# A change to a kernel

A Trainium2 kernel in Tile. Each change is traced through the code before it is run; then its result is given, and at the end why.

## The inputs

From the reference program:

~~~python
D_MODEL = 1024
BATCH = 1
SEQ = 256
DEPTH = 1
MOBA_HEADS = 8
MOBA_HEAD_DIM = 64
MOBA_BLOCK = 256
MOBA_TOPK = 3
MOBA_Q_CHUNK = 64
DIFF_HEADS = 4
DIFF_HEAD_DIM = 64
ATTN_Q_BLOCK = 128
ROPE_THETA = 10000.0
N_GROUPS = 4
EXPERTS_PER_GROUP = 8
N_EXPERTS = N_GROUPS * EXPERTS_PER_GROUP
EXPERT_TOPK = 2
D_EXPERT = 512
NORM_EPS = 1e-6
NEG_INF = -1e30
MOBA_WIDTH = MOBA_HEADS * MOBA_HEAD_DIM
DIFF_QK_WIDTH = DIFF_HEADS * 2 * DIFF_HEAD_DIM
DIFF_V_WIDTH = DIFF_HEADS * 2 * DIFF_HEAD_DIM
_SEGMENTS = (MOBA_WIDTH, MOBA_WIDTH, MOBA_WIDTH, DIFF_QK_WIDTH, DIFF_QK_WIDTH, DIFF_V_WIDTH, D_MODEL, D_MODEL)
IN_WIDTH = sum(_SEGMENTS)
IN_SPLITS = tuple(int(s) for s in np.cumsum(_SEGMENTS)[:-1])
kernel_name = 'hybrid_moba_diffattn_hmoe_adaln'
_drawn_inputs = setup_inputs
def setup_inputs(seed: int = 0) -> dict:
    key = jax.random.key(seed)
    ks = jax.random.split(key, 24)
    D = D_MODEL
    def nrm(k, shape, scale):
        return jax.random.normal(k, shape, jnp.float32) * scale
    return {
        'x': nrm(ks[0], (BATCH, SEQ, D), 1.0),
        'c': nrm(ks[1], (BATCH, D), 1.0),
        'w_ada': nrm(ks[2], (DEPTH, D, 6 * D), 0.5 * D ** -0.5),
        'b_ada': nrm(ks[3], (DEPTH, 6 * D), 0.02),
        'norm1_g': 1.0 + nrm(ks[4], (DEPTH, D), 0.02),
        'w_in': nrm(ks[5], (DEPTH, D, IN_WIDTH), D ** -0.5),
        'lambda_q1': nrm(ks[6], (DEPTH, DIFF_HEAD_DIM), 0.1),
        'lambda_k1': nrm(ks[7], (DEPTH, DIFF_HEAD_DIM), 0.1),
        'lambda_q2': nrm(ks[8], (DEPTH, DIFF_HEAD_DIM), 0.1),
        'lambda_k2': nrm(ks[9], (DEPTH, DIFF_HEAD_DIM), 0.1),
        'diff_subln_g': 1.0 + nrm(ks[10], (DEPTH, 2 * DIFF_HEAD_DIM), 0.02),
        'w_proj_moba': nrm(ks[11], (DEPTH, MOBA_WIDTH, D), MOBA_WIDTH ** -0.5),
        'w_proj_diff': nrm(ks[12], (DEPTH, DIFF_V_WIDTH, D), DIFF_V_WIDTH ** -0.5),
        'w_out': nrm(ks[13], (DEPTH, D, D), D ** -0.5),
        'norm2_g': 1.0 + nrm(ks[14], (DEPTH, D), 0.02),
        'w_group': nrm(ks[15], (DEPTH, D, N_GROUPS), D ** -0.5),
        'b_group': nrm(ks[16], (DEPTH, N_GROUPS), 0.01),
        'w_expert': nrm(ks[17], (DEPTH, D, N_EXPERTS), D ** -0.5),
        'b_expert': nrm(ks[18], (DEPTH, N_EXPERTS), 0.01),
        'w_gate': nrm(ks[19], (DEPTH, N_EXPERTS, D, D_EXPERT), D ** -0.5),
        'w_up': nrm(ks[20], (DEPTH, N_EXPERTS, D, D_EXPERT), D ** -0.5),
        'w_down': nrm(ks[21], (DEPTH, N_EXPERTS, D_EXPERT, D), D_EXPERT ** -0.5),
        'final_g': 1.0 + nrm(ks[22], (D,), 0.02),
    }
def setup_inputs(seed=0):
    import zlib
    import numpy as np
    out = dict(_drawn_inputs(seed))
    spreads = {}
    factors = {'b_ada': 2.98,
     'norm1_g': 7.835,
     'lambda_q1': 64.0,
     'lambda_k1': 5.392,
     'lambda_q2': 4.232,
     'lambda_k2': 8.0,
     'diff_subln_g': 8.0,
     'norm2_g': 5.443,
     'b_group': 8.0,
     'b_expert': 8.0,
     'final_g': 8.065}
    for name, (base, spread) in spreads.items():
        noise = np.random.default_rng([zlib.crc32(name.encode()), seed]).standard_normal(out[name].shape)
        drawn = base * np.exp(spread * noise) if base else spread * noise
        out[name] = jnp.asarray(drawn.astype(out[name].dtype))
    for name, factor in factors.items():
        out[name] = (out[name] * factor).astype(out[name].dtype)
    return out
~~~

## The kernel

This version passes the check below. Parts that the changes do not touch are left out, as marked.

~~~python
from contextlib import ExitStack
import numpy as np
import concourse.bass as bass
import concourse.tile as tile
from concourse import mybir
from concourse.bass import ds
from concourse._compat import with_exitstack
F32 = mybir.dt.float32
F32R = mybir.dt.float32r
BF = mybir.dt.bfloat16
I32 = mybir.dt.int32
U32 = mybir.dt.uint32
AF = mybir.ActivationFunctionType
OP = mybir.AluOpType
AX = mybir.AxisListType
PSUM = bass.MemoryType.PSUM
D = 1024
S = 256
KC = 8
NE = 32
FE = 512
EPS = 1e-6
NEG = -1e30
LAM_INIT = 0.8 - 0.6 * 1.0
SMALL = 5
SLOT = 8192
# ... lines 27 to 33 stand in the diff
PLACES = {"x": 25, "xH": 24, "xL": 23, "xn": 22, "xT": 21, "hT": 20, "wsp0": 14,
          "wsp": 20, "qk": 19, "rope": 18, "omf": 17, "g1b0": 17.5, "g1b1": 17.75, "cs": 13, "mask": 13 + 1 / 8,
          "p": 13 + 2 / 8, "v": 12, "part": 12.5, "pt": 26, "vrow": 26 + 1 / 8, "wrow": 26 + 9 / 16, "brow": 26 + 10 / 16,
          "sig0": 13, "sig1": 18, "omh": 26, "part1": 26.5, "mH": 24, "mL": 23, "x2T": 17, "hid": 26, "hq": 26 + 1 / 8,
          "rows": 26 + 2 / 8}
R_N1, R_B, R_N = 0, 8, 56
R_F, R_N2, R_SUB, R_LAM, R_M = 0, 8, 16, 17, 21
def constants():
    inv = (np.float32(1.0) / (np.float32(10000.0) ** (np.arange(0, 64, 2, dtype=np.float32) / np.float32(64)))).astype(np.float32)
    ang = np.arange(S, dtype=np.float32)[:, None] * inv[None, :]
    cos = np.cos(ang).astype(np.float32)
    sin = np.sin(ang).astype(np.float32)
    c = np.concatenate([cos, cos, -sin, sin], axis=1)
    return np.ascontiguousarray(c.reshape(2, 128, 2, 64).transpose(1, 0, 2, 3))
class Arena:
    def __init__(self, nc, size):
        self.nc = nc
        self.base = (nc.sbuf_base + 31) // 32 * 32
        nc.alloc_sbuf_tensor("arena", [128, self.base - nc.sbuf_base + size], mybir.dt.uint8)
        self.free = [(0, size)]
        self.n = 0
    def at(self, off, shape, dt, name):
        self.n += 1
        cols = int(np.prod(shape))
        t = self.nc.alloc_sbuf_tensor_at(f"{name}_{self.n}", [128, cols], dt, offset=self.base + off).ap()
        if len(shape) > 1:
            names = "abcde"[:len(shape)]
            t = t.rearrange(f"p ({' '.join(names)}) -> p {' '.join(names)}", **dict(zip(names[1:], shape[1:])))
        return t
    def get(self, size, high=False):
        best = None
        for i, (o, n) in enumerate(self.free):
# ... lines 66 to 93 left out
def tile_block(ctx: ExitStack, tc: tile.TileContext, d, out):
    nc = tc.nc
    sp, ve, sc, te, gp = nc.sync, nc.vector, nc.scalar, nc.tensor, nc.gpsimd
    ctx.enter_context(tc.manual_schedule(engines={mybir.EngineType.SP}))
    ar = Arena(nc, int(NSLOT * SLOT))
    cp = ctx.enter_context(tc.tile_pool(name="cp", bufs=1))
# ... lines 100 to 103 left out
    def rt(shape, name, dt=F32):
        return cp.tile([128] + shape, dt, name=name, bufs=1)
    def wk(name):
        return psw.tile([128, 512], F32, tag="wk", name=name)
    def v3(ap, k):
        return ap.rearrange("p (k n) -> p k n", k=k)
    def kp(ap):
        return ap.rearrange("(k p) n -> p k n", p=128)
    def pk(ap):
        return ap.rearrange("(p k) n -> p k n", p=128)
    held = {}
    def room(name, size):
        if name not in held:
            held[name] = ar.take(int(PLACES[name] * SLOT), size) if name in PLACES else ar.get(size, True)
            assert held[name] is not None, (name, ar.free)
    def big(name, shape, dt=F32):
        room(name, 4 * int(np.prod(shape)))
        return ar.at(held[name][0], shape, dt, name)
# ... lines 122 to 124 left out
    def drop(name):
        ar.put(held.pop(name))
    def cut(name, size):
        o, n = held[name]
        held[name] = (o, n - size)
        ar.put((o + n - size, size))
    class Turn:
        def __init__(self, name, size, bufs):
            self.name, self.size, self.bufs, self.i = name, size, bufs, 0
            room(name, size * bufs)
        def new(self, shape, dt=F32, name=None):
# ... lines 136 to 142 stand in the diff
            order.extend((kind, n, h) for h in range(2))
    order.extend([("adc", 1, 0), ("adc", 0, 0)])
    for q in range(4):
        order.extend([("winq", 1, q), ("winq", 0, q)])
        if q < 3:
            order.extend([("adc", 1, q + 1), ("adc", 0, q + 1)])
        order.append(("winq", 2, q))
    for w, aa in UNITS:
# ... lines 151 to 155 left out
    for kind, e in [(kind, e) for e in range(NE - 2) for kind in ("gu", "dn")] + \
            [("gu", NE - 2), ("gu", NE - 1), ("dn", NE - 2), ("dn", NE - 1)]:
        order.extend((kind, e, i) for i in range((2 if kind == "gu" else 1) * (2 if e < SMALL else 1) if (kind, e) != ("dn", NE - 1) else len(LAST)))
    got = {}
    extras = []
    state = {"i": 0, "end": None}
    def feed():
        while wanted:
            name, size = wanted[0]
            r = ar.get(size, True)
            if r is None:
                return
            held[name] = r
            wanted.pop(0)
        while state["i"] < len(order) and (state["i"] == 0 or order[state["i"] - 1] != state["end"]):
            u = order[state["i"]]
            kind, n, h = u
            shape = [4, 512]
            if kind == "gu":
                shape = [2, 2, 512] if n < SMALL else [8, 512]
            elif kind == "adc":
                shape = [8, 256]
# ... lines 178 to 184 stand in the diff
            t = ar.at(r[0], shape, F32, kind)
            rows, cols = slice(512 * h, 512 * h + 512), slice(512 * n, 512 * n + 512)
            if kind == "gu":
                for i, name in enumerate(("w_gate", "w_up")):
                    if n < SMALL:
                        sp.dma_start(t[:, i], pk(d[name][0, n])[:, 2 * h:2 * h + 2, :])
                    elif i == h:
                        sp.dma_start(t, pk(d[name][0, n]))
            elif kind == "adc":
                c = D * n + 256 * h
                sp.dma_start(t, kp(d["w_ada"][0, :, c:c + 256]))
            elif kind == "winq":
                sp.dma_start(t, kp(d["w_in"][0, 256 * h:256 * h + 256, cols]))
# ... lines 198 to 205 stand in the diff
            held[u] = r
            got[u] = t
            state["i"] += 1
            if extras and state["i"] > EXTRAS_AT:
                extras.pop(0)()
            if u == state["end"]:
                return
    def upto(u):
        state["end"] = u
        feed()
    def done(u):
        del got[u]
        drop(u)
    crow = cp.tile([KC, 128], F32, name="crow")
    vrow, wrow = big("vrow", [128])[0:R_N], big("wrow", [128])[0:R_M]
    gp.memset(wrow, 0.0)
    def row_load(eng, dst, n):
        eng.dma_start(dst, d[n].rearrange("(k p) -> k p" if n == "final_g" else "o (k p) -> (o k) p", p=128))
    row_load(sc, crow, "c")
    row_load(sc, vrow[R_N1:R_N1 + 8], "norm1_g")
    row_load(sc, vrow[R_B:R_B + 48], "b_ada")
    x_sb = big("x", [2, D])
    xH, xL = big("xH", [KC, S], F32R), big("xL", [KC, S], F32R)
    xn, xT, hT = big("xn", [2, D]), big("xT", [KC, S]), big("hT", [KC, S])
    for t in range(2):
        sp.dma_start(x_sb[:, t, :], d["x"][0, 128 * t:128 * t + 128, :])
    turns = {"wsp": Turn("wsp0", SLOT, 6)}
    cs = big("cs", [2, 2, 64])
    extras.append(lambda: sp.dma_start(cs, d["consts"]))
    extras.append(lambda: row_load(sp, wrow[R_F:R_F + 8], "final_g"))
    extras.append(lambda: row_load(sp, wrow[R_N2:R_N2 + 8], "norm2_g"))
    extras.append(lambda: sp.dma_start(wrow[R_SUB:R_SUB + 1], d["diff_subln_g"]))
    brow = big("brow", [2, 128])
    extras.append(lambda: sp.dma_start(brow[0:128:32], d["b_ada"][:, 2048:3072].rearrange("o (u i n) -> (o i) u n",
                                                                                         u=2, i=4)))
    for i, n in enumerate(("lambda_q1", "lambda_k1", "lambda_q2", "lambda_k2")):
        extras.append(lambda i=i, n=n: sp.dma_start(wrow[R_LAM + i:R_LAM + i + 1, 0:64], d[n]))
# ... lines 243 to 245 left out
    manual.enter_context(tc.manual_schedule(engines={mybir.EngineType.PE, mybir.EngineType.DVE,
                                                     mybir.EngineType.Activation, mybir.EngineType.Pool}))
    io128 = cp.tile([128, 128], F32, name="io128")
    gp.iota(io128, pattern=[[1, 128]], base=0, channel_multiplier=0, allow_small_or_imprecise_dtypes=True)
    pix = cp.tile([128, 1], F32, name="pix")
    gp.iota(pix, pattern=[[1, 1]], base=0, channel_multiplier=1, allow_small_or_imprecise_dtypes=True)
    ones = cp.tile([128, 128], F32, name="ones")
    ve.memset(ones, 1.0)
    nhalf = cp.tile([128, 1], F32, name="nhalf")
    ve.memset(nhalf, -0.5)
    ident = cp.tile([128, 128], F32, name="ident")
    ve.tensor_scalar(ident, io128, pix, None, op0=OP.is_equal)
# ... lines 258 to 261 left out
    gp.memset(oneb, 1.0)
    def warm(n, ps):
        for _ in range(n):
            te.matmul(ps, oneb, oneb[:, None, :].to_broadcast([128, 4, 128]), start=True, stop=True,
                      skip_group_check=True)
    def rstd(ss, n, name, meanwhile=None):
        w = ss.shape[-1]
# ... lines 269 to 271 left out
        ve.tensor_scalar(m, ss, 1.0 / n, EPS, op0=OP.mult, op1=OP.add)
        gp.tensor_tensor(y, m, nhalf.to_broadcast([128, w]), op=OP.pow)
# ... lines 274 to 281 left out
        ve.tensor_tensor(y, y, u, op=OP.mult)
# ... lines 283 to 287 left out
    def columns(rows, n, name):
        p = wk(name)
        te.transpose(p[:, :n], rows, ident[:n, :n])
        return p[:, :n]
    modT = cp.tile([128, 5, KC], F32, name="modT")
    parts = {}
    turns["part"] = Turn("part", 2048, 2)
    def c32(k):
        return ccol[:, k:k + 1].to_broadcast([128, 32])
    def group_sums(blocks, name):
        r = wk(name)
        for i, b in enumerate(blocks):
            te.transpose(r[:, 128 * i:128 * i + 128], b, ident)
        s4 = small.tile([128, 4], F32, tag="s4", name=name + "s")
        ve.tensor_reduce(s4, r.rearrange("p (i g c) -> p i g c", i=4, g=4)[:, :, :, 0], axis=AX.X, op=OP.add)
        return s4
    def ada_first(q, i):
        if i == 0:
            parts["first"] = turns["part"].new([2, 256])
        w = got[("adc", 1 - i, q)]
# ... lines 308 to 311 left out
        def keep():
            sc.activation(parts["first"][:, i, :], p[:, 0:256], AF.Copy)
        return keep
    def ada_first_sum(q):
        part = parts["first"]
        s4 = group_sums([part[:, i, 128 * j:128 * j + 128] for i in range(2) for j in range(2)], f"adq{q}")
        k = slice(2 * q, 2 * q + 2)
        ve.tensor_tensor(modT[:, 0:2, k], v3(s4, 2), ab[:, 0, :, k], op=OP.mult)
        ve.tensor_tensor(modT[:, 0:2, k], modT[:, 0:2, k], ab[:, 1, :, k], op=OP.add)
    def ada_four(u):
        p = wk(f"ada{u}")
        for h in range(2):
            w = got[("ada", u, h)]
# ... lines 325 to 329 left out
        sc.activation(parts[u], p, AF.Copy)
    def ada_sum(u):
        part = parts.pop(u)
        if u in (4, 5):
            q = wk(f"adaq{u}")
            for i in range(4):
                o, cols = slice(32 * i, 32 * i + 1), slice(128 * i, 128 * i + 128)
                ve.scalar_tensor_tensor(part[o, cols], brow[o, u - 4, :], 32.0, part[o, cols], op0=OP.mult, op1=OP.add)
            te.matmul(q, th.to_broadcast([128, 128]), part, start=True, stop=True)
            sc.activation(g1b[u - 4], q, AF.Copy)
            return
        seg, k = u // 2, slice(4 * (u % 2), 4 * (u % 2) + 4)
        s4 = group_sums([part[:, 128 * i:128 * i + 128] for i in range(4)], f"adaq{u}")
        if seg == 4:
            g = R_N2 + k.start
            ve.tensor_tensor(modT[:, 2, k], s4, wec[:, g:g + 4], op=OP.mult)
            ve.tensor_tensor(modT[:, 2, k], modT[:, 2, k], gb1[:, k], op=OP.add)
        else:
            ve.tensor_tensor(modT[:, {3: 3, 5: 4}[seg], k], s4, vec[:, R_B + 4 * u:R_B + 4 * u + 4], op=OP.add)
    def rows_of(q, i, k0, n, width=128):
        for k in range(n):
            te.matmul(q[:, 128 * k:128 * k + 128], modT[:, i, k0 + k:k0 + k + 1].to_broadcast([128, width]), ident,
                      start=True, stop=True, skip_group_check=True)
    ss1 = cp.tile([128, 2], F32, name="ss1")
    gp.tensor_tensor(ss1[:, 0:1], ones[:, 0:1], nhalf, op=OP.pow)
    warm(5, wk("warm0"))
    sc.activation(ccol, columns(crow, KC, "crow"), AF.Silu)
    warm(2, wk("warm1"))
    xt = [[psa.tile([128, 512], F32, tag="acc", name=f"xt{t}{g}") for g in range(2)] for t in range(2)]
    for t in range(2):
        for g in range(2):
            for i in range(4):
                c = 512 * g + 128 * i
                te.transpose(xt[t][g][:, 128 * i:128 * i + 128], x_sb[:, t, c:c + 128], ident)
    ve.scalar_tensor_tensor(xn[:, 0, :], x_sb[:, 0, :], 1.0, x_sb[:, 0, :], op0=OP.mult, op1=OP.mult,
                            accum_out=ss1[:, 0:1])
    sc.activation(xn[:, 1, :], x_sb[:, 1, :], AF.Square, accum_out=ss1[:, 1:2])
# ... lines 367 to 376 left out
    for t in range(2):
        te.matmul(rsp[:, 128 * t:128 * t + 128], rs1[:, t:t + 1].to_broadcast([128, 128]), ident, start=True, stop=True,
                  skip_group_check=True)
# ... lines 380 to 399 left out
    def piece(acc, chunk, lh, ll, k0, last, ts=(0, 1)):
# ... lines 401 to 408 left out
    def half(acc, u, lh, ll, h, last, tail=False):
# ... lines 410 to 422 left out
    def product(units, lh, ll, name, tail=False):
        acc = accs(name)
        for h, u in enumerate(units):
            last = h == len(units) - 1
# ... lines 427 to 492 left out
    def rope(acc, dst, nm, scale=1.0):
# ... lines 494 to 518 left out
    wec = cp.tile([128, R_M], F32, name="wec")
# ... lines 520 to 533 left out
    def softmax(qk, c, nm):
        s = [wk(f"s{nm}{c}{r}") for r in range(2)]
        for t, cols, keys in TQ:
            for r in range(2):
                rows = slice(64 * r, 64 * r + 64)
# ... lines 539 to 541 left out
        for r in range(2):
            p = p_t.new([384])
            m = small.tile([128, 4], F32, tag="sm", bufs=6, name=f"m{nm}{c}{r}")
            for t, cols, keys in TQ:
                ve.tensor_tensor_reduce(p[:, cols], s[r][:, cols], mask[:, 128 - 128 * t:], 1.0, 3e38, op0=OP.add, op1=OP.min,
                                        accum_out=m[:, t:t + 1])
                sc.activation(p[:, cols], p[:, cols], AF.Exp, bias=m[:, t:t + 1], scale=-1.0,
                              accum_out=m[:, 2 + t:3 + t])
# ... lines 550 to 552 left out
    def transpose_p(p, nm):
# ... lines 554 to 556 left out
        pt = pt_t.new([384])
# ... lines 558 to 588 left out
    for h in range(4):
        (p1, m1), (p2, m2) = softmax(qkd, h, "d")
        ve.tensor_scalar(m2[:, 2:4], m2[:, 2:4], nlam, None, op0=OP.mult)
        for t, cols, keys in TQ:
            ve.tensor_scalar(p1[:, cols], p1[:, cols], m1[:, 2 + t:3 + t], None, op0=OP.mult)
            ve.scalar_tensor_tensor(p1[:, cols], p2[:, cols], m2[:, 2 + t:3 + t], p1[:, cols], op0=OP.mult, op1=OP.add)
        pt = transpose_p(p1, f"d{h}")
# ... lines 596 to 601 left out
    sig = [big("sig0", [2, D])]
    feed()
    def gate(u):
        acc = in_proj(u)
        i, n = (u - 6) // 2, (u - 6) % 2
        for t in range(2):
            sc.activation(sig[i][:, t, 512 * n:512 * n + 512], acc[t], AF.Sigmoid)
# ... lines 609 to 611 left out
    for t in range(2):
        for h in range(4):
            vs = slice(128 * h, 128 * h + 128)
            sc.activation(ods[:, t, vs], od[t][:, vs], AF.Square, accum_out=sd[:, 4 * t + h:4 * t + h + 1])
    rsd = rstd(sd, 128, "rsd")
    omd = ar.at(held["qk"][0], [2, 4, S], F32R, "omd")
    for t in range(2):
        for h in range(4):
            vs = slice(128 * h, 128 * h + 128)
            ve.tensor_scalar(ods[:, t, vs], od[t][:, vs], rsd[:, 4 * t + h:4 * t + h + 1], None, op0=OP.mult)
        p = wk(f"odt{t}")
        for h in range(4):
            te.transpose(p[:, 128 * h:128 * h + 128], ods[:, t, 128 * h:128 * h + 128], ident)
        ts = slice(128 * t, 128 * t + 128)
        sc.activation(omd[:, 0, :, ts], v3(p, 4), AF.Copy, scale=gsub)
        ve.scalar_tensor_tensor(omd[:, 1, :, ts], v3(p, 4), gsub, omd[:, 0, :, ts].bitcast(F32),
# ... lines 628 to 630 left out
    sig.append(big("sig1", [2, D]))
    omh = big("omh", [4, S], F32R)
# ... lines 633 to 637 left out
    oml = ar.at(held["omf"][0], [4, S], F32R, "oml")
    sc.activation(omh, omf, AF.Copy)
# ... lines 640 to 643 left out
    mH, mL = big("mH", [KC, S], F32R), big("mL", [KC, S], F32R)
    feed()
    for n in range(2):
        y = [product([(kind, n, 0)], h, l, f"{kind}{n}")
             for kind, h, l in (("wpm", omh, oml), ("wpd", omd[:, 0], omd[:, 1]))]
        cols = slice(512 * n, 512 * n + 512)
        for t in range(2):
            for b in range(2):
                ve.tensor_tensor(sig[b][:, t, cols], sig[b][:, t, cols], y[b][t], op=OP.mult)
            ve.tensor_tensor(sig[0][:, t, cols], sig[0][:, t, cols], sig[1][:, t, cols], op=OP.add)
            p = wk(f"mt{n}{t}")
            for i in range(4):
                te.transpose(p[:, 128 * i:128 * i + 128], sig[0][:, t, 512 * n + 128 * i:512 * n + 128 * i + 128],
                             ident)
            ts = slice(128 * t, 128 * t + 128)
            sc.activation(mH[:, 4 * n:4 * n + 4, ts], v3(p, 4), AF.Copy)
            ve.tensor_sub(mL[:, 4 * n:4 * n + 4, ts], v3(p, 4), mH[:, 4 * n:4 * n + 4, ts].bitcast(F32))
    for n in ("sig0", "sig1", "omf", "omh", "qk"):
        drop(n)
    x2T = big("x2T", [4, S])
    feed()
    ve.tensor_scalar(modT[:, 2, :], modT[:, 2, :], -0.5, None, op0=OP.mult)
    pick = cp.tile([128, KC], F32, name="pick")
    ve.tensor_scalar(pick, io128[:, 0:128:16], pix, -16.0, op0=OP.subtract, op1=OP.is_gt)
    pick0 = rt([KC], "pick0")
    ve.tensor_scalar(pick0, io128[:, 0:128:16], pix, 0.0, op0=OP.subtract, op1=OP.is_le)
    ve.tensor_tensor(pick, pick, pick0, op=OP.mult)
    ix = ar.at(held["x2T"][0], [8, 8, 16], F32, "ix")
    ve.tensor_copy(ix, ident.rearrange("p (b i) -> p i b", i=8)[:, :, None, :].to_broadcast([128, 8, 8, 16]))
    pp = wk("pp")
    for i in range(8):
        te.matmul(pp[:, 16 * i:16 * i + 16], ix[:, i].rearrange("p a b -> p (a b)"),
                  modT[:, 2:4, :].rearrange("p v k -> p (v k)"), start=True, stop=True)
    pv = pp[:, 0:128].rearrange("p (i v k) -> p v i k", i=8, v=2)
    ve.tensor_tensor(pv, pv, pick[:, None, None, :].to_broadcast([128, 2, 8, 8]), op=OP.mult)
    ve.tensor_reduce(modP, pv, axis=AX.X, op=OP.add)
    iom = cp.tile([128, NE], F32, name="iom")
    gp.iota(iom, pattern=[[1, NE]], base=0, channel_multiplier=0, allow_small_or_imprecise_dtypes=True)
    gof = cp.tile([128, 4, 8], F32, name="gof")
    gp.iota(gof, pattern=[[1, 4], [0, 8]], base=0, channel_multiplier=0, allow_small_or_imprecise_dtypes=True)
    slots = cp.tile([128, 4, 32], F32, name="slots")
    gp.iota(slots, pattern=[[512, 4], [1, 32]], base=0, channel_multiplier=0, allow_small_or_imprecise_dtypes=True)
    slots = slots.rearrange("p a b -> p (a b)")
    e512 = cp.tile([1, NE], BF, name="e512")
    ve.tensor_scalar(e512, iom[0:1, :], 512.0, None, op0=OP.mult)
    trib = cp.tile([128, 128], BF, name="trib")
    ve.tensor_scalar(trib, io128, pix, None, op0=OP.is_gt)
    cb_ps = wk("cb_ps")
    for k in range(KC):
        te.matmul(cb_ps[0:1, 0:40], modT[:, 3, k:k + 1], wge[:, k, :], start=k == 0, stop=k == KC - 1)
    ve.tensor_tensor(bge, cb_ps[0:1, 0:40], bge, op=OP.add)
    for k in range(KC):
        ve.tensor_scalar(wge[:, k, :], wge[:, k, :], modT[:, 2, k:k + 1], None, op0=OP.mult)
# ... lines 697 to 699 left out
    ss2, ms2, m2 = rt([2, 2], "ss2"), rt([2], "ms2"), rt([2], "m2")
    lp = [wk(f"lg{t}") for t in range(2)]
    for n in range(2):
        acc = product([("wo", n, 0), ("wo", n, 1)], mH, mL, f"wo{n}", tail=n == 1)
        cols = slice(512 * n, 512 * n + 512)
        for t in range(2):
            ts = slice(128 * t, 128 * t + 128)
            ve.tensor_tensor(acc[t], acc[t], g1b[n], op=OP.mult)
            ve.tensor_tensor(x_sb[:, t, cols], x_sb[:, t, cols], acc[t], op=OP.add)
            p = wk(f"x2t{t}{n}")
            for i in range(4):
                te.transpose(p[:, 128 * i:128 * i + 128], x_sb[:, t, 512 * n + 128 * i:512 * n + 128 * i + 128], ident)
            sc.activation(acc[t], x_sb[:, t, cols], AF.Square, accum_out=ss2[:, t, n:n + 1])
            if (n, t) == (1, 1):
                ve.tensor_copy(x2T[:, :, ts], v3(p, 4))
            else:
                sc.activation(x2T[:, :, ts], v3(p, 4), AF.Copy)
            for k in range(4 * n, 4 * n + 4):
                te.matmul(lp[t][:, 0:40], x2T[:, k - 4 * n, ts], wge[:, k, :], start=k == 0, stop=k == KC - 1)
            if n == 0:
                ve.tensor_scalar(ms2[:, t:t + 1], ss2[:, t, 0:1], 1.0 / D, EPS, op0=OP.mult, op1=OP.add)
# ... lines 721 to 724 left out
    lg = rt([2, 40], "lg")
    mt = rt([2, NE], "mt", BF)
    idx = rt([2, 2], "idx")
    v8 = rt([2, 8], "v8")
    g8 = rt([2, 8], "g8")
    rs2 = rt([2, 1], "rs2")
    ms = rt([2, 2], "ms")
    pj = rt([NE], "pj")
    pos_ps = wk("pos_ps")
    pos = pos_ps[:, 0:2 * NE].rearrange("p (t n) -> p t n", t=2)
    for t in range(2):
        m, u = m2[:, t:t + 1], rt([2], f"u2{t}")
        r = rs2[:, t, :]
        ve.scalar_tensor_tensor(m, ss2[:, t, 1:2], 1.0 / D, ms2[:, t:t + 1], op0=OP.mult, op1=OP.add)
        gp.tensor_tensor(u[:, 0:1], m, nhalf, op=OP.pow)
# ... lines 740 to 742 left out
        gi = rt([8], f"gi{t}", U32)
        gf = rt([1], f"gf{t}")
# ... lines 745 to 747 left out
        me = rt([NE], f"me{t}")
        ve.tensor_scalar(me, gof.rearrange("p a b -> p (a b)"), gf, NEG, op0=OP.not_equal, op1=OP.mult)
        ve.tensor_tensor(me, me, lg[:, t, 8:40], op=OP.add)
        ei = rt([8], f"ei{t}", U32)
# ... lines 752 to 754 left out
        oh = rt([NE], f"oh{t}")
        ve.tensor_scalar(oh, iom, idx[:, t, 0:1], None, op0=OP.is_equal)
        ve.scalar_tensor_tensor(mt[:, t, :], iom, idx[:, t, 1:2], oh, op0=OP.is_equal, op1=OP.add)
        te.matmul(pos[:, t, :], oneb[0:1, :], e512, start=True, stop=False)
        if t == 1:
            te.matmul(pos[:, t, :], oneb, mt[:, 0, :], start=False, stop=False)
        te.matmul(pos[:, t, :], trib, mt[:, t, :], start=False, stop=True)
        for i in range(2):
            ve.scalar_tensor_tensor(pj, iom, idx[:, t, i:i + 1], pos[:, t, :],
                                    op0=OP.is_equal, op1=OP.mult, accum_out=ms[:, t, i:i + 1])
    psy = ctx.enter_context(tc.tile_pool(name="psy", bufs=1, space=PSUM, reuse_waits="tile"))
    y = psy.tile([128, 2, D], F32, name="y")
    class Batch:
        def __init__(self, base, piece, mb=None, width=128):
            self.base, self.width = base, width
            o = held[piece][0]
            for n, shape in (("t1", [2, width]), ("pr", [2, width]), ("tw", [2, width]), ("xe", [KC, width])):
                setattr(self, n, ar.at(o, shape, F32, n))
                o += 4 * int(np.prod(shape))
            self.outs = piece + "o"
            self.ready = 0
            self.mb = ms if mb is None else mb
            if base and mb is None:
                self.mb = small.tile([128, 2, 2], F32, tag="mb", name=f"mb{base}")
                ve.tensor_scalar(self.mb, ms, -16.0 * base, None, op0=OP.add)
        def out_piece(self):
            o = held[self.outs][0]
            self.pt, self.dq = ar.at(o, [S], F32, "pt"), ar.at(o + 4 * S, [D], F32, "dq")
# ... lines 783 to 788 left out
        def gather(self, s):
# ... lines 790 to 792 left out
            r = ar.at(held["rows"][0], [D], F32, "rows")[0:w]
            for g in range(2):
                p = wk(f"xr{self.base}{s.start}{g}")
                for t in range(2):
                    te.matmul(p[0:w, :], self.pr[:, t, 0:w], x_sb[:, t, 512 * g:512 * g + 512], start=t == 0, stop=t == 1)
                sc.activation(r[:, 512 * g:512 * g + 512], p[0:w, :], AF.Copy)
            q = [wk(f"xe{self.base}{s.start}{i}") for i in range(2)]
            for i in range(KC):
                te.transpose(q[i // 4][:, w * (i % 4):w * (i % 4) + w], r[:, i::8], ident[0:w, 0:w])
# ... lines 802 to 805 left out
        def gather_first(self):
            s = slice(0, 32)
            self.one_hots(s)
            self.ready = s.stop
            p = wk(f"xr{self.base}")
            for t in range(2):
                xp = x_sb[:, t, :].rearrange("p (c i) -> p i c", i=8)
# ... lines 813 to 815 left out
            r = self.tw.rearrange("p t n -> p (t n)")
            sc.activation(r, p[:, 0:256], AF.Copy)
            q = wk(f"xs{self.base}")
            wps = wk("wps")
            warm(2, wps)
            for h in range(2):
                te.transpose(q[:, 128 * h:128 * h + 128], r[:, 128 * h:128 * h + 128], ident)
            src = q[:, 0:256].rearrange("p (h g s) -> p g h s", h=2, g=4)
            xe = self.xe[:, :, s].rearrange("p (g h) s -> p g h s", h=2)
            sc2, sh2 = (modP[:, i, :].rearrange("p (g h) -> p g h", h=2)[:, :, :, None].to_broadcast([128, 4, 2, 32])
                        for i in range(2))
            ve.tensor_tensor(xe, src, sc2, op=OP.mult)
            ve.tensor_tensor(xe, xe, sh2, op=OP.add)
            warm(2, wps)
            self.one_hots(slice(32, 128))
            self.ready = 128
        def weights(self):
            w = self.width
            for t in range(2):
                ve.tensor_scalar(self.tw[:, t, :], slots[:, 0:w], self.mb[:, t, 1:2], wts[:, t, 1:2], op0=OP.is_equal,
# ... lines 836 to 841 stand in the diff
            sc.activation(self.pt[0:w, :], p[0:w, 0:256], AF.Copy)
        def combine(self, rows, last=False):
            for t in range(2):
# ... lines 845 to 850 stand in the diff
    cur = Batch(0, "batch0")
    room("rows", 4 * D)
    hid_t = Turn("hid", 512, 2)
    hq_t = Turn("hq", 512, 2)
    feed()
    g2g = [None]
    def swiglu(gu, nm):
        hid = hid_t.new([128])
        sc.activation(hid, gu[:, 0:128], AF.Silu)
        ve.tensor_tensor(hid, hid, gu[:, 128:256], op=OP.mult)
        hq = hq_t.new([4, 32])
        ve.transpose(hq, hid.rearrange("p (a b) -> p b a", b=4))
        return hq.rearrange("p a b -> p (a b)")
    def up(gu, xe, w, first, last):
        for j in range(4):
            te.matmul(gu[32 * j:32 * j + 32, 0:256], xe, w[:, :, 128 * j:128 * j + 128], start=first, stop=last)
    def down(dn, hq, w, k):
        for j in range(4):
            te.matmul(dn[32 * j:32 * j + 32, 0:256], hq[:, 32 * k:32 * k + 32], w[:, 256 * j:256 * j + 256],
                      start=k == 0, stop=k == 3)
    def scale_g2(dq, s, dn):
        for j in range(4):
            r = slice(32 * j, 32 * j + 32)
            ve.tensor_tensor(dq[s, 256 * j:256 * j + 256], dn[r, 0:256], g2g[0][r, :], op=OP.mult)
    def hidden(e, b):
        s = slice(32 * (e % 4), 32 * (e % 4) + 32)
        gu = wk(f"gu{e}")
        for q in range(4 if e < SMALL else 2):
            w = got[("gu", e, q)]
            for k in range(2 * q, 2 * q + 2) if e < SMALL else ():
                up(gu, b.xe[:, k, s], w[:, :, k - 2 * q, :], k == 0, k == KC - 1)
            for k in () if e < SMALL else range(KC):
                for j in range(4):
                    te.matmul(gu[32 * j:32 * j + 32, 128 * q:128 * q + 128], b.xe[:, k, s],
                              w[:, k, 128 * j:128 * j + 128], start=k == 0, stop=k == KC - 1)
# ... lines 886 to 892 stand in the diff
            g2g[0] = big("g2g", [256])
            q = wk("g2g")
            for j in range(4):
                rows_of(q[32 * j:32 * j + 32], 4, 2 * j, 2, 32)
            ve.tensor_copy(g2g[0], q[:, 0:256])
        dn = wk(f"dn{e}")
        n = 2 if e < SMALL else 4
        for i in range(4 // n):
            w = got[("dn", e, i)]
            if (e, i) == (0, 0):
                want(b.outs, OUTS)
            for k in range(n * i, n * i + n):
# ... lines 905 to 970 stand in the diff
                te.matmul(y[:, t, 512 * n:512 * n + 512], ident, x_sb[:, t, 512 * n:512 * n + 512],
                          start=True, stop=False, skip_group_check=True)
    wts = rt([2, 2], "wts")
    gw = rt([2, 1], "gw")
    nmx = rt([2, 1], "nmx")
    def pick_weights():
        ve.tensor_scalar(nmx, g8[:, :, 0:1], -1.0, None, op0=OP.mult)
        for t in range(2):
            sc.activation(rt([4], f"gx{t}"), lg[:, t, 0:4], AF.Exp, bias=nmx[:, t, :], accum_out=gw[:, t, :])
        ve.tensor_tensor(wts[:, :, 1:2], v8[:, :, 1:2], v8[:, :, 0:1], op=OP.subtract)
        sc.activation(wts[:, :, 1:2], wts[:, :, 1:2], AF.Exp)
        ve.scalar_tensor_tensor(wts[:, :, 0:1], wts[:, :, 1:2], 1.0, gw, op0=OP.add, op1=OP.mult)
        ve.reciprocal(wts[:, :, 0:1], wts[:, :, 0:1])
        ve.tensor_tensor(wts[:, :, 1:2], wts[:, :, 1:2], wts[:, :, 0:1], op=OP.mult)
    mo = rt([2, 2], "mo")
    tbi = rt([NOV + 1], "tbi", I32)
    def overflow_rows():
        le = ar.at(held["rows"][0], [NOV * NE + 8 * NE], F32, "le")
        o, le = le[:, NOV * NE:], le[:, 0:NOV * NE].rearrange("p (a b) -> p a b", a=NOV)
        cnt, nch, inc, exc, *oj = (o[:, NE * i:NE * i + NE] for i in range(8))
        cnt_ps = wk("cnt_ps")
        for t in range(2):
            te.matmul(cnt_ps[:, 0:NE], oneb, mt[:, t, :], start=t == 0, stop=t == 1)
        ve.tensor_copy(cnt, cnt_ps[:, 0:NE])
        ve.tensor_scalar(nch, cnt, 32.0, None, op0=OP.is_gt)
        for j in range(2, 8):
            ve.scalar_tensor_tensor(nch, cnt, 32.0 * j, nch, op0=OP.is_gt, op1=OP.add)
        ve.tensor_tensor_scan(inc, ones[:, 0:NE], nch, 0.0, op0=OP.mult, op1=OP.add)
        ve.tensor_tensor(exc, inc, nch, op=OP.subtract)
        tbf = rt([NOV + 1], "tbf")
        ve.tensor_tensor(le[0:1], inc[0:1, None, :].to_broadcast([1, NOV, NE]),
                         io128[0:1, 0:NOV, None].to_broadcast([1, NOV, NE]), op=OP.is_le)
        ve.tensor_reduce(tbf[0:1, 0:NOV], le[0:1], axis=AX.X, op=OP.add)
        ve.tensor_scalar(tbf[0:1, 0:NOV], tbf[0:1, 0:NOV], NE - 1.0, None, op0=OP.min)
        ve.tensor_copy(tbf[0:1, NOV:NOV + 1], inc[0:1, NE - 1:NE])
        ve.tensor_copy(tbi[0:1], tbf[0:1])
        ob = rt([2, 2], "ob")
        for t in range(2):
            for i in range(2):
                ve.scalar_tensor_tensor(oj[2 * t + i], iom, idx[:, t, i:i + 1], exc, op0=OP.is_equal,
                                        op1=OP.mult, accum_out=ob[:, t, i:i + 1])
        po, vd = rt([2, 2], "po"), rt([2, 2], "vd")
        ve.scalar_tensor_tensor(po, idx, -512.0, ms, op0=OP.mult, op1=OP.add)
        ve.scalar_tensor_tensor(mo, ob, 32.0, po, op0=OP.mult, op1=OP.add)
        ve.tensor_scalar(vd, po, 32.0, None, op0=OP.is_ge)
        ve.scalar_tensor_tensor(mo, mo, -31.0, vd, op0=OP.add, op1=OP.mult)
        ve.tensor_scalar(mo, mo, -1.0, None, op0=OP.add)
    def overflow():
        assert state["i"] == len(order)
        wb = big("wb", [2, 1024])
# ... lines 1021 to 1023 left out
        with tc.If(n > 0):
            with tc.For_i(0, n) as i:
                e = sp.value_load(tbi[0:1, ds(i, 1)], min_val=0, max_val=NE - 1)
                b.gather(slice(0, 32))
                b.weights()
                ve.tensor_scalar(mo, mo, -32.0, None, op0=OP.add)
                gu = wk("ogu")
                for k in range(KC):
                    w = v3(wb[:, k % 2, :], 2)
                    for i, name in enumerate(("w_gate", "w_up")):
                        rows = d[name][0, ds(e, 1), :, :]
                        sp.dma_start(w[:, i, :], rows.rearrange("o (p k) n -> (o p) k n", k=8)[:, k, :])
                    up(gu, b.xe[:, k, :], w, k == 0, k == KC - 1)
                hq = swiglu(gu, "o")
                dn = wk("odn")
                for k in range(4):
                    w = wb[:, k % 2, :]
                    rows = d["w_down"][0, ds(e, 1), :, :]
                    sp.dma_start(w, rows.rearrange("o (p k) n -> (o p) k n", k=4)[:, k, :])
                    down(dn, hq, w, k)
                scale_g2(b.dq, slice(0, 32), dn)
                b.combine(slice(0, 32))
# ... lines 1046 to 1049 left out
    first_rows()
    with tc.manual_schedule(engines={mybir.EngineType.PE, mybir.EngineType.DVE}):
        cur.gather_first()
    nxt = None
    for e in range(NE):
        if e % 4 == 0 and e >= 4:
            cur.out_piece()
        if e == OV_AT - 2:
# ... lines 1058 to 1069 stand in the diff
        if e == 0:
            cur.gather(slice(32, 128))
# ... lines 1072 to 1078 stand in the diff
            want("batch1o", OUTS)
        if e % 4 == 2 and e + 4 < NE:
# ... lines 1081 to 1115 stand in the diff
        'b_expert', 'w_gate', 'w_up', 'w_down', 'final_g']
def kernel(**inputs):
    import concourse.bacc as _bacc
    from concourse.bass_utils import run_bass_kernel_spmd as _run
    nc = _bacc.Bacc("TRN2", target_bir_lowering=False, num_devices=1, dynamic_dma_scratch_size=DMA_SCRATCH)
    arrays, aps = {}, {}
    for name in _INS + ["consts"]:
        a = np.ascontiguousarray(inputs[name]) if name != "consts" else constants()
        arrays[f"in_{name}_dram"] = a
        aps[name] = nc.dram_tensor(f"in_{name}_dram", a.shape, mybir.dt.from_np(a.dtype), kind="ExternalInput").ap()
    o = nc.dram_tensor("out_0_dram", (1, S, D), F32, kind="ExternalOutput").ap()
# ... lines 1127 to 1130 left out
~~~

## The check

Each version is built for the chip and then run in the instruction-level simulator with its race detector on. The run must end, and the outputs must be finite and agree with the reference within bounds. A version can fail by a data race, a semaphore race, a deadlock, NaN or inf, wrong values, a read of memory that it has not written, or a refusal by the build. The simulator fills memory that was never written with NaN and refuses most reads of bytes that still belong to an earlier tile. Tile gives a tile its slot at its first write; tiles of one tag take their slots in the order in which the code first writes them, while other ready work may be reordered; a deadlock over slots is found when the kernel is built.

## Change 1, to the kernel above

~~~diff
--- before.py
+++ after.py
@@ -27,7 +27,6 @@
 NSLOT = 26.75
 NOV = 15
 OV_AT = NE - 3
-FGP = 512
 EXTRAS_AT = 2
 UNITS = ((4, (4,)), (3, (5,)), (5, (8,)), (6, (9, 6)), (7, (7,)), (8, (10,)), (9, (11,)))
 DMA_SCRATCH = 1024
@@ -136,7 +135,7 @@
             off = held[self.name][0] + self.size * (self.i % self.bufs)
             self.i += 1
             return ar.at(off, shape, dt, name or self.name)
-    LAST = tuple((256 * i, 256) for i in range(4))
+    LAST = ((0, 3), (3, 1))
     order = []
     def both(kind, *units):
         for n in units:
@@ -178,7 +177,7 @@
             elif kind == "winq":
                 shape = [2, 512]
             elif kind == "dn":
-                shape = [2 if n < SMALL else 4, 1024 if n < NE - 1 else LAST[h][1]]
+                shape = [2 if n < SMALL else 4 if n < NE - 1 else LAST[h][1], 1024]
             r = ar.get(4 * int(np.prod(shape)))
             if r is None:
                 return
@@ -198,8 +197,8 @@
             elif kind == "dn" and n < NE - 1:
                 sp.dma_start(t, pk(d["w_down"][0, n])[:, 2 * h:2 * h + shape[0], :])
             elif kind == "dn":
-                c, w = LAST[h]
-                sp.dma_start(t, pk(d["w_down"][0, n, :, c:c + w]))
+                k, w = LAST[h]
+                sp.dma_start(t, pk(d["w_down"][0, n])[:, k:k + w, :])
             else:
                 src = {"ada": "w_ada", "win": "w_in", "wpm": "w_proj_moba", "wpd": "w_proj_diff", "wo": "w_out"}[kind]
                 sp.dma_start(t, kp(d[src][0, rows, cols]))
@@ -836,6 +835,18 @@
                                  op1=OP.mult)
                 ve.scalar_tensor_tensor(self.tw[:, t, :], self.t1[:, t, :], wts[:, t, 0:1], self.tw[:, t, :],
                                         op0=OP.mult, op1=OP.add)
+            if self.base == 32 * (NE - 4):
+                self.pt4 = ar.at(held["tail"][0] + 4 * D, [4, S], F32, "pt4")
+                tw4 = ar.at(held["fo"][0], [2, 4, 4, 32], F32, "tw4")
+                for t in range(2):
+                    sc.activation(tw4[:, t], self.tw[:, t].rearrange("p (i s) -> p i s", i=4)[:, :, None, :]
+                                  .to_broadcast([128, 4, 4, 32]), AF.Copy)
+                for i in range(4):
+                    p = wk(f"pt4{i}")
+                    for t in range(2):
+                        te.transpose(p[:, 128 * t:128 * t + 128], tw4[:, t, i].rearrange("p j s -> p (j s)"), ident)
+                    sc.activation(self.pt4[:, i, :], p[:, 0:256], AF.Copy)
+                return
             p = wk(f"pt{self.base}")
             for t in range(2):
                 te.transpose(p[0:w, 128 * t:128 * t + 128], self.tw[:, t, :], ident)
@@ -845,6 +856,13 @@
                 for n in range(2):
                     te.matmul(y[:, t, 512 * n:512 * n + 512], self.pt[rows, 128 * t:128 * t + 128],
                               self.dq[rows, 512 * n:512 * n + 512], start=False, stop=last, skip_group_check=True)
+        def add(self, i, dn):
+            q = self.dq[:, 256 * i:256 * i + 256]
+            ve.tensor_tensor(q, dn[:, 0:256], g2g[0], op=OP.mult)
+            for j, t in ((0, 0), (2, 0), (1, 1), (3, 1), (0, 1), (2, 1), (1, 0), (3, 0)):
+                r = slice(32 * j, 32 * j + 32)
+                te.matmul(y[:, t, 256 * j:256 * j + 256], self.pt4[r, i, 128 * t:128 * t + 128], q[r, :],
+                          start=False, stop=i == 3, skip_group_check=True)
     BATCH, OUTS = 7 * 1024, 5 * 1024
     want("batch0", BATCH)
     feed()
@@ -886,7 +904,7 @@
             done(("gu", e, q))
             feed()
             if e == NE - 1:
-                warm(3, y[:, 0, 0:512])
+                warm(3, wk(f"warm{q}"))
         return swiglu(gu, e)
     def outputs(e, b, hq):
         if e == 0:
@@ -905,66 +923,50 @@
                 down(dn, hq, w[:, k - n * i, :], k)
             done(("dn", e, i))
             feed()
-        if e == NE - 2:
-            warm(4, y[:, 0, 0:512])
         if e == 0:
             b.out_piece()
+        if e >= NE - 4:
+            b.add(e % 4, dn)
+            return
         scale_g2(b.dq, slice(32 * (e % 4), 32 * (e % 4) + 32), dn)
     def last_outputs(hq, b):
         e = NE - 1
-        tail = len(LAST) - 1
-        m3, ss3 = rt([2], "m3"), rt([2, tail + 2], "ss3")
-        ve.memset(ss3[:, :, tail + 1], EPS * D)
-        with tc.manual_schedule(engines={mybir.EngineType.PE, mybir.EngineType.DVE, mybir.EngineType.Activation}):
-            def first(i):
-                c, n = LAST[i]
-                n //= 4
-                dn = wk(f"dn{e}{i}")
-                w = got[("dn", e, i)]
-                for k in range(4):
-                    for j in range(4):
-                        te.matmul(dn[32 * j:32 * j + 32, 0:n], hq[:, 32 * k:32 * k + 32], w[:, k, n * j:n * j + n],
-                                  start=k == 0, stop=k == 3)
-                for j in range(4):
-                    r = slice(32 * j, 32 * j + 32)
-                    ve.tensor_tensor(b.dq[96:128, c + n * j:c + n * j + n], dn[r, 0:n], g2p[r, c // 4:c // 4 + n],
-                                     op=OP.mult)
-            first(0)
-            for i, (c, n) in enumerate(LAST):
-                cols = slice(c, c + n)
-                if i < tail:
-                    first(i + 1)
-                z = [wk(f"z{i}{t}") for t in range(2 if i == tail else 1)]
-                zs = [z[t % len(z)][:, n * t:n * t + n] for t in range(2)]
-                for t in range(2):
-                    te.matmul(zs[t], b.pt[:, 128 * t:128 * t + 128], b.dq[:, cols], start=True, stop=True)
-                if i < tail:
-                    ve.tensor_tensor(fo[:, :, cols], v3(z[0][:, 0:2 * n], 2), ysb[:, :, cols], op=OP.add)
-                for t in range(2):
-                    if i == tail:
-                        ve.tensor_tensor(fo[:, t, cols], zs[t], ysb[:, t, cols], op=OP.add)
-                    if (i, t) == (tail, 1):
-                        ve.scalar_tensor_tensor(junk2[:, 0:n], fo[:, t, cols], 1.0, fo[:, t, cols], op0=OP.mult,
-                                                op1=OP.mult, accum_out=ss3[:, t, i:i + 1])
-                    else:
-                        sc.activation(junk[:, 0:n], fo[:, t, cols], AF.Square, accum_out=ss3[:, t, i:i + 1])
-                if c < FGP:
-                    gp.tensor_tensor(fo[:, :, cols], fo[:, :, cols], fg[:, None, cols].to_broadcast([128, 2, n]),
-                                     op=OP.mult)
-            ve.tensor_reduce(m3, ss3, axis=AX.X, op=OP.add)
-            q3, u3, r3 = rt([2], "q3"), rt([2], "u3"), rt([2], "r3")
-            gp.tensor_tensor(q3, m3, nhalf.to_broadcast([128, 2]), op=OP.pow)
-            for t in range(2):
-                ve.scalar_tensor_tensor(u3[:, t:t + 1], q3[:, t:t + 1], m3[:, t:t + 1], q3[:, t:t + 1], op0=OP.mult,
-                                        op1=OP.mult)
-            for t in range(2):
-                ve.scalar_tensor_tensor(r3[:, t:t + 1], u3[:, t:t + 1], -3.0, q3[:, t:t + 1], op0=OP.add, op1=OP.mult)
-            for t in range(2):
-                r, rows = r3[:, t:t + 1], slice(128 * t, 128 * t + 128)
-                sc.activation(fo[:, t, 0:FGP], fo[:, t, 0:FGP], AF.Copy, scale=r)
-                ve.scalar_tensor_tensor(fo[:, t, FGP:D], fo[:, t, FGP:D], r, fg[:, FGP:D], op0=OP.mult, op1=OP.mult)
-                for cols in (slice(0, FGP), slice(FGP, D)):
-                    sp.dma_start(out[0, rows, cols], fo[:, t, cols])
+        m3, ss3 = rt([2], "m3"), rt([2], "ss3")
+        q3, u3, r3 = rt([2], "q3"), rt([2], "u3"), rt([2], "r3")
+        dn = wk(f"dn{e}")
+        for i, (k0, n) in enumerate(LAST):
+            w = got[("dn", e, i)]
+            for k in range(n):
+                down(dn, hq, w[:, k, :], k0 + k)
+        b.add(3, dn)
+        halves = [slice(512 * n, 512 * n + 512) for n in range(2)]
+        def power(t):
+            i = slice(t, t + 1)
+            ve.tensor_scalar(m3[:, i], ss3[:, i], EPS * D, None, op0=OP.add)
+            gp.tensor_tensor(q3[:, i], m3[:, i], nhalf, op=OP.pow)
+        def newton(t):
+            i = slice(t, t + 1)
+            ve.scalar_tensor_tensor(u3[:, i], q3[:, i], m3[:, i], q3[:, i], op0=OP.mult, op1=OP.mult)
+            ve.scalar_tensor_tensor(r3[:, i], u3[:, i], -3.0, q3[:, i], op0=OP.add, op1=OP.mult)
+        def with_g(t, n):
+            ve.tensor_tensor(fo[:, t, halves[n]], y[:, t, halves[n]], fg[:, halves[n]], op=OP.mult)
+        for t in range(2):
+            sc.activation(junk, y[:, t, :], AF.Square, accum_out=ss3[:, t:t + 1])
+        with_g(0, 0)
+        with_g(0, 1)
+        power(0)
+        with_g(1, 0)
+        newton(0)
+        power(1)
+        with_g(1, 1)
+        newton(1)
+        for t, n in ((0, 0), (0, 1), (1, 0), (1, 1)):
+            o = fo[:, t, halves[n]]
+            if (t, n) == (1, 1):
+                ve.tensor_scalar(o, o, r3[:, t:t + 1], None, op0=OP.mult)
+            else:
+                sc.activation(o, o, AF.Copy, scale=r3[:, t:t + 1])
+            sp.dma_start(out[0, 128 * t:128 * t + 128, halves[n]], o)
     def first_rows():
         for t in range(2):
             for n in range(2):
@@ -1058,12 +1060,24 @@
             want("wb", SLOT)
             want("ov", 2 * 1024)
             want("ovo", OUTS)
+        if e == NE - 4:
+            fg, junk = (ar.at(held["tail"][0] + o, [D], F32, "tail") for o in (0, 4 * (D + 4 * S)))
+            fo = big("fo", [2, D])
+            for n in range(2):
+                q = wk(f"fg{n}")
+                for k in range(4):
+                    te.matmul(q[:, 128 * k:128 * k + 128],
+                              wec[:, R_F + 4 * n + k:R_F + 4 * n + k + 1].to_broadcast([128, 128]), ident,
+                              start=True, stop=True, skip_group_check=True)
+                ve.tensor_scalar(fg[:, 512 * n:512 * n + 512], q, -16.0, None, op0=OP.mult)
+            cur.weights()
         hq = hidden(e, cur)
         if e == NE - 2:
-            with tc.manual_schedule(engines={mybir.EngineType.PE}):
+            with tc.manual_schedule(engines={mybir.EngineType.PE, mybir.EngineType.DVE, mybir.EngineType.Activation}):
                 hq, hl = hidden(NE - 1, cur), hq
-                warm(3, y[:, 0, 0:512])
+                warm(3, wk("warm2"))
                 outputs(e, cur, hl)
+                warm(6, wk("warm3"))
                 last_outputs(hq, cur)
             break
         outputs(e, cur, hq)
@@ -1072,7 +1086,7 @@
             pick_weights()
         if e == 4:
             overflow_rows()
-        if e % 4 == 0:
+        if e % 4 == 0 and e < NE - 4:
             cur.weights()
         if e == 1:
             want("batch1", BATCH)
@@ -1081,35 +1095,12 @@
             nxt = Batch(32 * (e + 2), f"batch{(e + 2) // 4 % 2}")
             nxt.gather(slice(0, 128))
         if e == NE - 6:
-            for n, k in (("tail", 4096 + 2048 + 1024), ("fo", SLOT)):
+            for n, k in (("tail", 4 * (2 * D + 4 * S)), ("fo", SLOT)):
                 want(n, k)
-        if e == NE - 4:
-            o = held["tail"][0]
-            fg, junk, junk2, g2p = (ar.at(o + i, [n], F32, "tail")
-                                    for i, n in ((0, D), (4096, 256), (5120, 256), (6144, 256)))
-            fo = big("fo", [2, D])
-            for n in range(2):
-                q = wk(f"fg{n}")
-                for k in range(4):
-                    te.matmul(q[:, 128 * k:128 * k + 128],
-                              wec[:, R_F + 4 * n + k:R_F + 4 * n + k + 1].to_broadcast([128, 128]), ident,
-                              start=True, stop=True, skip_group_check=True)
-                ve.tensor_scalar(fg[:, 512 * n:512 * n + 512], q, -16.0, None, op0=OP.mult)
-            q = wk("g2p")
-            for c, n in LAST:
-                n //= 4
-                for j in range(4):
-                    k, i = divmod(c + n * j, 128)
-                    te.matmul(q[32 * j:32 * j + 32, c // 4:c // 4 + n], modT[:, 4, k:k + 1].to_broadcast([128, 32]),
-                              ident[:, i:i + n], start=True, stop=True, skip_group_check=True)
-            ve.tensor_copy(g2p, q[:, 0:256])
         if e == OV_AT:
             overflow()
-            ysb = ar.at(held["x"][0], [2, D], F32, "ysb")
-            for t in range(2):
-                sc.activation(ysb[:, t, :], y[:, t, :], AF.Copy)
         if e % 4 == 3:
-            cur.combine(slice(0, 128), e == NE - 5)
+            cur.combine(slice(0, 128))
             cur = nxt
 _INS = ['x', 'c', 'w_ada', 'b_ada', 'norm1_g', 'w_in', 'lambda_q1', 'lambda_k1', 'lambda_q2', 'lambda_k2',
         'diff_subln_g', 'w_proj_moba', 'w_proj_diff', 'w_out', 'norm2_g', 'w_group', 'b_group', 'w_expert',
~~~

### Trace

1. Hunks in order.
- `FGP` removed. `LAST` becomes `((0, 3), (3, 1))`: two row pieces of the last `w_down`, shapes [3, 1024] and [1, 1024], loaded as `[:, k:k + w, :]`.
- `weights()`: for base `32 * 28 = 896`, builds `tw4` in `held["fo"]` and `pt4` in `held["tail"]`, with four `wk` tiles.
- New `add(i, dn)`: a VectorE product into `dq`, then eight 32-row matmuls accumulating into PSUM `y`.
- Warm-ups move from `y` to `wk` tiles. `outputs` calls `add` for e ≥ 28.
- `last_outputs`: reads `y` directly on ScalarE and VectorE, writes `fo`, `junk`, `m3`, `ss3`, `q3`, `u3`, `r3`.
- The `fg` build moves before `hidden(28)`, followed by `cur.weights()`. `tail` grows. `ysb`, `g2p`, `junk2` go. `combine` loses its stop flag.

2. Loads of `LAST`. `len(LAST)` = 2 gives units ("dn", 31, 0) and ("dn", 31, 1). Piece 0 is [3, 1024] = 12288 bytes, rows k = 0..2. Piece 1 is 4096 bytes, k = 3. In `last_outputs`, `down(dn, hq, w[:, k, :], k0 + k)` runs k = 0, 1, 2, 3 with `start=k == 0`, `stop=k == 3`. The row mapping `pk(...)[:, k, :]` agrees with `hq[:, 32 * k:...]`, as for the other experts. The 12288-byte piece is smaller than the 16384 bytes of an ordinary [4, 1024] expert piece. `ar.get` is left out.

3. Layout of `tail`. Size is `4 * (2048 + 1024)` = 12288 bytes.
- `fg`: offset 0, bytes 0..4096.
- `pt4`: offset `4 * D` = 4096, shape [4, 256] fp32, bytes 4096..8192.
- `junk`: offset `4 * (1024 + 1024)` = 8192, bytes 8192..12288.

The three are disjoint and fill the room exactly. The room grows by 5120 bytes. Is it held by e = 28? `want` at e = 26 queues it, and `feed` serves `wanted` before any weight load. The free list cannot be formed from the printed lines.

4. `tw4` in `fo`. [2, 4, 4, 32] fp32 = 4096 bytes inside an 8192-byte slot. `self.tw` is written by the first loop of `weights()` before the copy. `tw4[:, t]` receives tw[p, (i s)] repeated over j. The transpose of `tw4[:, t, i]` gives out[(j s), token], so `pt4[32j + s, i, 128t + token]` holds the weight of slot s of expert i, copied to every quadrant. Later `fo` is written in full under its own name by `with_g` before any read of it. The transposes that read `tw4` feed `pt4`, which feeds the `add` matmuls, which feed `y`, which `with_g` reads. That chain puts the overwrite after the last read.

5. `dq` in `add`. `cur.out_piece()` runs at e = 28 before `hidden`. `q = dq[:, 256i:256i + 256]`, for i = 0..3, covers columns 0..1024 on 128 partitions, written before the matmuls read it. The product has one PSUM input, `dn`, and one SBUF input, `g2g[0]`, which is legal on VectorE. `dn[32j + s, c]` is output column 256j + c, and `g2g` has the same layout in `scale_g2`. The matmul contracts rows 32j..32j+32 into `y[:, t, 256j:256j + 256]`, which is arithmetically right.

6. Banks of `y`. `y` is [128, 2, 1024] fp32: four banks of 512 columns, bank = 2t + j // 2. The operands start at partition 32j, so each matmul runs on row tile j. M = 128, so each writes all four quadrants. The sequence in `add`:
- (0,0): row tile 0, bank 0
- (2,0): row tile 2, bank 1
- (1,1): row tile 1, bank 2
- (3,1): row tile 3, bank 3
- (0,1): row tile 0, bank 2
- (2,1): row tile 2, bank 3
- (1,0): row tile 1, bank 0
- (3,0): row tile 3, bank 1

Every bank is written by two different row tiles within one `add`. Bank 2 gets row tile 1 at the third matmul and row tile 0 at the fifth. Bank 0 gets row tile 0 first and row tile 1 seventh.

7. Does anything keep those writes apart? All eight depend on the same VectorE write of `q` and on `pt4`, so they become ready together. They write disjoint columns of the single tile `y`, so no data dependency links them. Tile gives two TensorE instructions queue order only, which suffices except across row tiles. Its remedy is one PSUM tile per row tile, and here all share `y`. The Trainium skill, "TensorE: Matmul & The Clock Gate", states that matmuls on distinct row groups run concurrently, starting about 4 ns apart. A 256-column fp32 matmul streams for at least 256 cycles. So (1,1) can still be writing bank 2 when (0,1) begins: (0,1) needs only row tile 0 to be free, and (0,0) started before (1,1). The Trainium skill, "PSUM — Partial Sum Buffer", states that different row tiles cannot access one bank at once, that software must synchronise them, and that such writes, in one tiling mode and into one bank and quadrant, raise a collision at 4 or more fp32 columns. The interleaved order spaces the pairs by two matmuls but adds no semaphore. The old `combine(slice(0, 128))` used full 128-row operands. The overflow `combine(slice(0, 32))` stays on row tile 0. The conflict is new and is first met in `add(0, dn)` at e = 28.

8. Accumulation flags. `first_rows` opens each bank with `start=True`. All later writes use `start=False`. The warm-ups with `start=True` no longer target `y`, so the written bits stay set. `overflow()` at e = 29 accumulates between `add(1)` and `add(2)`, and addition order does not matter. `add(3)` carries `stop=True` after it.

9. The `wk` slots. In the manual block, `gu31` and its two warm tiles are allocated, then `warm2`, `dn30`, `warm3`, `dn31`. `gu31` is released only after `swiglu`, which follows `warm0` and `warm1`. Warm tiles have no readers, so their release needs only their own matmuls. With a single slot, `warm0` would need the slot of `gu31` and block. The pool's `bufs` line is left out.

10. Final norm. The squares of `y[:, t, :]` accumulate into `ss3`. `m3 = ss3 + EPS * D`, `q3 = m3^-0.5`, `r3 = (q3²·m3 − 3)·q3 ≈ −2·q3`. With `fg = −16·g`, the product is 32·g/√m3, and √D = 32. ScalarE and VectorE both read banks of `y`, and Tile's bank tracker serialises two engines within one tensor. The GpSimd `pow` touches SBUF only. `ss3`, `m3`, `q3`, `u3` and `r3` are each written per column before their read. Each `out` half is stored after its scale.

11. Weighing. Shapes, values and flags close. The arena fit and the `wk` depth rest on lines left out. The one fault the printed lines show is in steps 6 and 7: matmuls on different row tiles write the same bank of `y` with only queue order between them, in every `add`, on every schedule. The forecast is a PSUM bank conflict, reported as a data race at e = 28.

Verdict before the run: it fails with a data race (chance of passing: 33 in 100).

### Result

The version failed with a data race.

~~~text
PsumBankConflict: PSUM bank conflict (core 0): PE WRITE(y_2382) and the earlier PE WRITE(y_2382) both use PSUM bank 6, partitions 0-31, and nothing orders them: the earlier instruction is PE instruction #3478 and engine PE is only synchronized with PE instructions through #3475. PSUM collision: two Tensor Engine matmuls from different row tiles (stationary operands at SBUF partitions 32 and 0, tiling mode 32x128) write the same PSUM bank quadrant (partitions 0-127 and 0-127) without ordering. The PE array runs different row tiles of one tiling mode concurrently; on trn2 this is NRT error 1004 (PSUM_COLLISION) at 4 or more fp32 columns per matmul and silently wrong sums at 1-2 columns.
Prior Instruction I-5587 :  PE Matmult out=[dt.float32@y_2382_set+1280:[[2048, 128], [1, 256]]] in=[dt.float32@dq_463_5451_set+32768:[[1024, 32], [1, 256]], dt.float32@pt4_467_5471_set+32896:[[1024, 32], [1, 128]]] start_tensor_calc=False stop_tensor_calc=False tile_size=(32, 128) tile_position=(32, 0) 
Current Instruction I-5589 :  PE Matmult out=[dt.float32@y_2382_set+1024:[[2048, 128], [1, 256]]] in=[dt.float32@dq_463_5451_set:[[1024, 32], [1, 256]], dt.float32@pt4_467_5471_set+128:[[1024, 32], [1, 128]]] start_tensor_calc=False stop_tensor_calc=False tile_size=(32, 128) tile_position=(0, 0) 
~~~

## Trying a fix

Steps 6 and 7 found it: I-5587 is pair (1,1), row tile 32 at `y` offset 1280; I-5589 is (0,1), row tile 0 at 1024; both hit bank 6, PE being synchronized only through #3475. Each bank needs one row tile: 64-row operands with zeroed off-blocks, kept in `dq`.

~~~diff
--- before.py
+++ after.py
@@ -837,4 +837,5 @@
                                         op0=OP.mult, op1=OP.add)
             if self.base == 32 * (NE - 4):
+                ve.memset(self.dq, 0.0)
                 self.pt4 = ar.at(held["tail"][0] + 4 * D, [4, S], F32, "pt4")
                 tw4 = ar.at(held["fo"][0], [2, 4, 4, 32], F32, "tw4")
@@ -858,10 +859,13 @@
                               self.dq[rows, 512 * n:512 * n + 512], start=False, stop=last, skip_group_check=True)
         def add(self, i, dn):
-            q = self.dq[:, 256 * i:256 * i + 256]
-            ve.tensor_tensor(q, dn[:, 0:256], g2g[0], op=OP.mult)
-            for j, t in ((0, 0), (2, 0), (1, 1), (3, 1), (0, 1), (2, 1), (1, 0), (3, 0)):
-                r = slice(32 * j, 32 * j + 32)
-                te.matmul(y[:, t, 256 * j:256 * j + 256], self.pt4[r, i, 128 * t:128 * t + 128], q[r, :],
-                          start=False, stop=i == 3, skip_group_check=True)
+            q = self.dq[:, 512 * (i % 2):512 * (i % 2) + 512]
+            for j in range(4):
+                r, c = slice(32 * j, 32 * j + 32), 256 * (j % 2)
+                ve.tensor_tensor(q[r, c:c + 256], dn[r, 0:256], g2g[0][r, :], op=OP.mult)
+            for t in range(2):
+                for n in range(2):
+                    r = slice(64 * n, 64 * n + 64)
+                    te.matmul(y[:, t, 512 * n:512 * n + 512], self.pt4[r, i, 128 * t:128 * t + 128], q[r, :],
+                              start=False, stop=i == 3, skip_group_check=True)
     BATCH, OUTS = 7 * 1024, 5 * 1024
     want("batch0", BATCH)
~~~

Row tile 0 now writes only banks 0 and 2 of `y`, row tile 64 only banks 1 and 3, in every `add`. Zeros in the off-blocks remove the cross terms. Two 512-column buffers fill the 1024 columns of `dq`; their reuse by experts two apart is a dependency that Tile sees. The remaining risks are the overflow's 32-row matmuls next to 64-row ones, and a fault in the final norm that the stop hid. Passing is likely. Chance of passing: 82 in 100.

The patched version passed the check.

The run reported no conflict on `y`, and the outputs agree; nothing was run on a chip, and whether the overflow loop ran is not shown. The patch cures the fault: within `add` each bank receives one row tile. "Each bank needs one row tile" is too strong, since a wait between the tiles also separates them. Given up are the single 128-partition product and four-way row tiling.

## Why change 1 failed

Before the change `combine` was the one that accumulated into `y`, with `slice(0, 128)` or `slice(0, 32)`, both starting at row 0, so two different row tiles never met there. On a chip, not run here, both sources give error 1004 at 256 columns.

The trace in hindsight. Step 7 decided it, on step 6's bank table. One clause of step 7 is false: the order spaces the two writes of a bank by two matmuls only in banks 2 and 3, while in banks 0 and 1 they stand six places apart (first and seventh, second and eighth). The verdict does not depend on it.

The operands in the message place the call. Rows of `dq` and `pt4` both hold 1024 elements, so `dq` +32768 is partition 32, column 0, and `pt4` +32896 is partition 32, i = 0, t = 1. That is `add(0, dn)` at e = 28, as steps 7 and 11 forecast.

Steps 2 and 3 rested on the left-out arena code, step 9 on the left-out `bufs` line. Both doubts are settled: the version built and ran up to the conflict, so `tail` found room and the `wk` slots did not deadlock. The trace named no second fault, and the patched version, which leaves the final norm as it was, passed.

To carry over. When a change adds matmuls whose operands start at different 32-partition rows and that write one PSUM tile, compute the bank (fp32 offset // 512) of each output and check that no 32-partition quadrant of a bank receives two row tiles of one tiling mode without a wait or an explicit drain that orders them. Disjoint columns and an interleaved issue order do not separate them.
